# A change to a kernel

A Trainium2 kernel in Tile. Each change is traced through the code before it is run; then its result is given, and at the end why.

## The inputs

From the reference program:

~~~python
D_MODEL = 1024
BATCH = 1
SEQ = 2048
DEPTH = 1
DEC_BATCH = 8
DEC_SEQ = 8
PAST_LEN = 8192
PAGE_SIZE = 128
HEAD_DIM = 64
ATT_HEADS = 8
ATT_W = ATT_HEADS * HEAD_DIM
RWKV_HEADS = 8
RWKV_W = RWKV_HEADS * HEAD_DIM
MIX_W = ATT_W + RWKV_W
DIL_BRANCHES = ((128, 1), (512, 4), (2048, 16))
MAX_WINDOW = 2048
ROT_DIM = HEAD_DIM // 4
ROPE_THETA = 500000.0
DECAY_LORA = 64
AAA_LORA = 64
GATE_LORA = 128
RWKV_IN = 3 * RWKV_W + DECAY_LORA + AAA_LORA + GATE_LORA
IN_W = 3 * ATT_W + RWKV_IN
D_FF = 4 * D_MODEL
NORM_EPS = 1e-6
LNX_EPS = 64e-5
kernel_name = 'hybrid_dilated_attn_rwkv7_step'
_drawn_inputs = setup_inputs
def setup_inputs(seed: int = 0) -> dict:
    key = jax.random.key(seed)
    ks = jax.random.split(key, 32)
    f32 = jnp.float32
    nrm = lambda kk, shape, s: jax.random.normal(kk, shape, f32) * s
    WB = min(MAX_WINDOW, PAST_LEN)
    return {
        'x_prompt': nrm(ks[0], (BATCH, SEQ, D_MODEL), 1.0),
        'x_sample': nrm(ks[1], (DEC_BATCH, DEC_SEQ, D_MODEL), 1.0),
        'cache_k': nrm(ks[2], (DEPTH, DEC_BATCH, WB, ATT_HEADS, HEAD_DIM), 1.0),
        'cache_v': nrm(ks[3], (DEPTH, DEC_BATCH, WB, ATT_HEADS, HEAD_DIM), 1.0),
        'state_wkv': nrm(ks[4], (DEPTH, DEC_BATCH, RWKV_HEADS, HEAD_DIM, HEAD_DIM), 0.3),
        'state_shift': nrm(ks[5], (DEPTH, DEC_BATCH, RWKV_IN), 1.0),
        'c_prompt': nrm(ks[6], (BATCH, D_MODEL), 1.0),
        'c_sample': nrm(ks[7], (DEC_BATCH, D_MODEL), 1.0),
        'norm1_g': 1.0 + nrm(ks[8], (DEPTH, D_MODEL), 0.05),
        'norm2_g': 1.0 + nrm(ks[9], (DEPTH, D_MODEL), 0.05),
        'w_ada': nrm(ks[10], (DEPTH, D_MODEL, 6 * D_MODEL), 0.5 * D_MODEL ** -0.5),
        'b_ada': nrm(ks[11], (DEPTH, 6 * D_MODEL), 0.02),
        'w_in': nrm(ks[12], (DEPTH, D_MODEL, IN_W), D_MODEL ** -0.5),
        'w_out': nrm(ks[13], (DEPTH, MIX_W, D_MODEL), MIX_W ** -0.5),
        'mu': jax.random.uniform(ks[14], (DEPTH, RWKV_IN), f32),
        'w0': jax.random.uniform(ks[15], (DEPTH, RWKV_W), f32, -4.0, 1.0),
        'w2': nrm(ks[16], (DEPTH, DECAY_LORA, RWKV_W), 0.5 * DECAY_LORA ** -0.5),
        'a0': nrm(ks[17], (DEPTH, RWKV_W), 0.5),
        'a2': nrm(ks[18], (DEPTH, AAA_LORA, RWKV_W), 0.5 * AAA_LORA ** -0.5),
        'g2': nrm(ks[19], (DEPTH, GATE_LORA, RWKV_W), GATE_LORA ** -0.5),
        'k_k': 0.85 + nrm(ks[20], (DEPTH, RWKV_W), 0.1),
        'k_a': 1.0 + nrm(ks[21], (DEPTH, RWKV_W), 0.1),
        'r_k': nrm(ks[22], (DEPTH, RWKV_HEADS, HEAD_DIM), 0.1),
        'lnx_g': 1.0 + nrm(ks[23], (DEPTH, RWKV_W), 0.05),
        'lnx_b': nrm(ks[24], (DEPTH, RWKV_W), 0.02),
        'w_ff1': nrm(ks[25], (DEPTH, D_MODEL, D_FF), D_MODEL ** -0.5),
        'w_ff2': nrm(ks[26], (DEPTH, D_FF, D_MODEL), D_FF ** -0.5),
        'normf_g': 1.0 + nrm(ks[27], (D_MODEL,), 0.05),
    }
def setup_inputs(seed=0):
    import zlib
    import numpy as np
    out = dict(_drawn_inputs(seed))
    spreads = {}
    factors = {'cache_k': 3.057, 'lnx_g': 8.0, 'lnx_b': 34.024, 'norm2_g': 3.293}
    for name, (base, spread) in spreads.items():
        noise = np.random.default_rng([zlib.crc32(name.encode()), seed]).standard_normal(out[name].shape)
        drawn = base * np.exp(spread * noise) if base else spread * noise
        out[name] = __import__('jax').numpy.asarray(drawn.astype(out[name].dtype))
    for name, factor in factors.items():
        out[name] = (out[name] * factor).astype(out[name].dtype)
    return out
~~~

## The kernel

This version passes the check below. Parts that the changes do not touch are left out, as marked.

~~~python
from contextlib import ExitStack
from itertools import chain
import numpy as np
import concourse.bass as bass
import concourse.tile as tile
from concourse import mybir
F32 = mybir.dt.float32
F32R = mybir.dt.float32r
BF16 = mybir.dt.bfloat16
AF = mybir.ActivationFunctionType
ALU = mybir.AluOpType
AX = mybir.AxisListType
PSUM = bass.MemoryType.PSUM
DRAM = bass.MemoryType.DRAM
D = 1024
KD = 8
SEQ = 2048
NS = 64
NB = 8
HD = 64
ATT = 512
RIN = 1792
RB = 14
# ... lines 24 to 40 left out
def _consts():
# ... lines 42 to 48 left out
    c["masks"] = np.tile(np.concatenate([strict, incl], 1), (2, 1))
    b = (s // 8 == t // 8).astype(f)
    c["masks_s"] = np.tile(np.concatenate([strict * b, incl * b], 1), (2, 1))
# ... lines 52 to 61 left out
    c["rope"] = np.concatenate([np.cos(ang), np.sin(ang)], 1).astype(f)
# ... lines 63 to 88 left out
    c["maskb"] = ((np.arange(128) % 64)[:, None] // 8 == np.arange(8)[None]).astype(f)
# ... lines 90 to 105 left out
class Step:
    def __init__(self, tc, I, O):
        self.tc, self.nc, self.I, self.O = tc, tc.nc, I, O
# ... lines 109 to 111 left out
    def plan(self, t0, t1, n):
        self.pl = [t0, (t1 - t0) / n]
        self.tick()
    def tick(self):
        self.tc.cur_priority = (1 << 20) + int(100 * self.pl[0])
        self.pl[0] += self.pl[1]
    def pool(self, name, bufs=1, space=None):
# ... lines 119 to 121 left out
        nc, I = self.nc, self.I
# ... lines 123 to 139 left out
    def params(self, G, psp):
        nc = self.nc
        rows = {"b_ada": "bada", "norm1_g": "g1", "norm2_g": "g2n", "mu": "mu", "w0": "w0", "a0": "a0", "k_k": "k_k",
                "k_a": "k_a", "r_k": "r_k", "lnx_g": "lg", "lnx_b": "lb"}
        t = G.tile([128, 128], F32, name="prow", tag="prow")
        at, n = {}, 0
# ... lines 146 to 152 left out
        pt = psp.tile([128, 128], F32, name="prps", tag="tr")
# ... lines 154 to 165 left out
    def ada_c(self, G, psp):
        nc, c = self.nc, self.c
        cs = G.tile([72, 3, 128], F32, name="cs", tag="h32")
# ... lines 169 to 175 left out
        pt = psp.tile([128, 72], F32, name="cps", tag="tr")
# ... lines 177 to 186 left out
    def ada_part(self, m, G, psp, nk, load):
        nc = self.nc
        pt = psp.tile([128, 256], F32, name="mps", tag=self.ada_ps)
        for i in range(KD // nk):
            w = load(i)
            self.tc.cur_priority += ML
            for k in range(nk * i, nk * (i + 1)):
                for q in range(4):
                    nc.tensor.matmul(
                        pt[32 * q:32 * q + 32], self.cT[:, k], w[:, k - nk * i, 256 * q:256 * q + 256],
                        start=k == 0, stop=k == KD - 1, tile_position=(0, 32 * q),
# ... lines 198 to 200 left out
        ms = G.tile([128, 256], F32, name="ms", tag="pev")
# ... lines 202 to 205 left out
        sl = slice(8 * m, 8 * m + 8)
        nc.vector.tensor_tensor(
            self.ada[:, sl].rearrange("p (q h) i -> p h q i", h=2),
            mt[:, :, :, 0:9],
            self.bada[:, sl].rearrange("p (q h) -> p h q", h=2)[:, :, :, None].to_broadcast([128, 2, 4, 9]),
# ... lines 211 to 213 left out
    def ada_rest(self, G, psp):
        for m in range(2, 6):
            yield from self.ada_part(m, G, psp, 1, lambda i: self.ada_load(m, i, G, "stg", 1))
# ... lines 217 to 229 left out
    def norm_A(self, xt, rows, pool):
        nc = self.nc
        sq = pool.tile([128, D], BF16, name="sqj", tag=SQ if "rlu" in pool.b else "h32")
        st = pool.tile([128, 2], F32, name="st", tag="st")
        ss, rs = st[0:rows, 0:1], st[0:rows, 1:2]
        nc.scalar.activation(sq[0:rows], xt, AF.Square, accum_out=ss)
        nc.scalar.activation(rs, ss, AF.Ln, scale=1.0 / D, bias=self.eps[0:rows])
        nc.scalar.activation(rs, rs, AF.Exp, scale=-0.5)
        nc.scalar.activation(xt, xt, AF.Copy, scale=rs)
    def norm_B(self, xt, pool, rows, A, B, hhi, hlo, c0, sample, psp, pstag):
        nc = self.nc
        h32 = pool.tile([128, KD, 128], F32, name="h32", tag="h32")
        for hb in range(2):
            pt = psp.tile([128, 4, 128], F32, name="trps", tag=pstag)
            for k in range(4):
                kk = 4 * hb + k
                self.tc.cur_priority += TL
                nc.tensor.transpose(pt[:, k, 0:rows], xt[:, kk * 128:(kk + 1) * 128], self.ident[0:rows, 0:rows])
                self.tc.cur_priority -= TL
            if not sample:
                for k in range(4):
                    kk = 4 * hb + k
                    nc.vector.tensor_scalar(
                        h32[:, kk, 0:rows], pt[:, k, 0:rows], A[:, kk, 0:1], B[:, kk, 0:1], op0=ALU.mult, op1=ALU.add
                    )
            else:
                sl = slice(4 * hb, 4 * hb + 4)
                for k in range(4):
                    kk = 4 * hb + k
                    o = h32[:, kk, 0:rows].rearrange("p (b i) -> p b i", i=8)
# ... lines 260 to 268 left out
            sl = slice(4 * hb, 4 * hb + 4)
            hi, lo = hhi[:, sl, c0:c0 + rows], hlo[:, sl, c0:c0 + rows]
            nc.scalar.activation(hi, h32[:, sl, 0:rows], AF.Copy)
            eng = nc.vector if hb else nc.gpsimd
            eng.tensor_tensor(lo, h32[:, sl, 0:rows], hi.bitcast(F32), op=ALU.subtract)
        if NH:
            return
        hi, lo = hhi[:, :, c0:c0 + rows], hlo[:, :, c0:c0 + rows]
        nc.scalar.activation(hi, h32[:, :, 0:rows], AF.Copy)
        eng = nc.vector if (c0 // 128) % 2 else nc.gpsimd
        eng.tensor_tensor(lo, h32[:, :, 0:rows], hi.bitcast(F32), op=ALU.subtract)
# ... lines 280 to 287 left out
    def x_tile(self, j, X, norm=True):
        xt = X.tile([128, D], F32, name="xt", tag="xt")
        self.nc.sync.dma_start(xt, self.I["x_prompt"][0, 128 * j:128 * (j + 1)])
        if norm:
            self.norm_A(xt, 128, X)
        return xt
    def w_in(self, c0, G):
# ... lines 295 to 299 left out
        for h in range(2):
            sl = slice(128 * h, 128 * h + 128)
            sg = G.tile([128, KD, 128], F32, name="stg", tag="stg")
            src = self.I["w_in"][0][:, c0 + 128 * h:c0 + 128 * h + 128]
            nc.sync.dma_start(sg, src.rearrange("(k p) c -> p k c", p=128))
            self.split(hi[:, :, sl], lo[:, :, sl], sg)
        return hi, lo
    def in_stage(self, s, G, psg, x0=(), first=None):
        nc, I, O = self.nc, self.I, self.O
        last = s == SEQ // TS - 1
        T = TS + (NS if last else 0)
        t0 = s * TS
        NW = TS + NS
        hhi = G.tile([128, KD, NW], F32R, name="hhi", tag="hhi", bufs=1)
        hlo = G.tile([128, KD, NW], F32R, name="hlo", tag="hlo", bufs=1)
        xs = [(I["x_prompt"][0, t0 + 128 * j:t0 + 128 * (j + 1)], 128, False) for j in range(4)]
        if last:
            xs.append((I["x_sample"].rearrange("b i d -> (b i) d"), NS, True))
        pend = None
        for j, (src, rows, smp) in enumerate(xs + [(None, 0, False)]):
            if src is not None:
                if j < len(x0):
                    xt = x0[j]
                    if j > 1:
# ... lines 324 to 326 left out
                        self.norm_A(xt, rows, G)
                else:
                    xt = G.tile([128, D], F32, name="xt", tag="xt")[0:rows]
                    nc.sync.dma_start(xt, src)
                    self.norm_A(xt, rows, G)
                new = (xt, G, rows, self.A1, self.B1, hhi, hlo, 128 * j, smp, psg, "tr")
# ... lines 333 to 341 left out
        for pb in (6, 0, 1, 2, 3, 4, 5):
            cols = self.halves(T) if last or pb == 6 else [(0, TS)]
            hi, lo = wblock(3 * ATT + pb * 256)
            evs = [G.tile([128, NW], F32, name="pev", tag="pev", bufs=2) for _ in range(2)]
            for c0, n in cols:
                for h in range(2):
                    pt = psg.tile([128, 512], F32, name="mmps", tag="mm")
                    wsl = slice(128 * h, 128 * h + 128)
                    self.mm3(
# ... lines 351 to 353 left out
                        lambda k: hhi[:, k, c0:c0 + n],
                        lambda k: hlo[:, k, c0:c0 + n],
# ... lines 356 to 365 left out
        rope = G.tile([128, 5, 16], F32, name="rope", tag="rope", bufs=2)
        nc.sync.dma_start(rope[:, 0:4], I["rope"][t0:t0 + TS].rearrange("(j p) e -> p j e", p=128))
        if last:
            nc.sync.dma_start(rope[0:NS, 4], I["rope"][SEQ:SEQ + NS])
        for cb in range(6):
            hi, lo = wblock(cb * 256)
            kind, hh = cb // 2, (cb % 2) * 256
            for jp in range(3 if last else 2):
                nj, rows = (2, 128) if jp < 2 else (1, NS)
                pt = psg.tile([128, 2, 256], F32, name="mmps", tag="mm")
                for j in range(nj):
                    tok = slice(128 * (2 * jp + j), 128 * (2 * jp + j) + rows)
                    self.mm3(
                        pt[0:rows, j],
                        lambda k: hhi[:, k, tok],
                        lambda k: hlo[:, k, tok],
# ... lines 382 to 385 left out
                ev = G.tile([128, 2, 256], F32, name="qev", tag="pev", bufs=2)
                e = ev[0:rows, 0:nj]
                nc.scalar.activation(e, pt[0:rows, 0:nj], AF.Copy, scale=-0.125 if kind == 0 else 1.0)
                if kind < 2:
                    e4 = e.rearrange("p j (h e) -> p j h e", e=HD)
                    rp = rope[0:rows, 2 * jp:2 * jp + nj]
# ... lines 392 to 394 left out
                    rt = G.tile([128, 4, 64], F32, name="rt", tag="rt", bufs=2)
                    r4 = [rt[0:rows, i].rearrange("p (j h e) -> p j h e", h=4, e=8)[:, 0:nj] for i in range(4)]
# ... lines 397 to 408 left out
                        else O["k_win" if kind == 1 else "v_win"][0, 0].rearrange("t h e -> t (h e)")[r0:r0 + 256, hh:hh + 256]
                    )
                    nc.sync.dma_start(dst.rearrange("(j p) c -> p j c", p=128), ev)
                else:
                    dst = (
                        self.qd[SEQ:SEQ + NS, hh:hh + 256]
                        if kind == 0
                        else O["k_new" if kind == 1 else "v_new"][0].rearrange("b i h e -> (b i) (h e)")[:, hh:hh + 256]
                    )
                    nc.sync.dma_start(dst, e[:, 0])
    def rwkv_setup(self):
        nc, I, c = self.nc, self.I, self.vc
        def cst(key, shape, src=None):
            t = c.tile(shape, F32, name="r_" + key)
# ... lines 423 to 429 stand in the diff
        self.bones = self.bones_r.bitcast(F32)
        self.cent = c.tile([128, 128], F32R, name="cent")
        nc.vector.scalar_tensor_tensor(self.cent, self.bones, -1.0 / 64, self.ident, op0=ALU.mult, op1=ALU.add)
        self.wa2 = c.tile([128, ATT], F32, name="wa2")
        nc.sync.dma_start(self.wa2[0:64], I["w2"][0])
        nc.sync.dma_start(self.wa2[64:128], I["a2"][0])
        self.g2 = cst("g2", [128, ATT], I["g2"][0])
        self.om = c.tile([128, RB], F32, name="om")
        nc.vector.tensor_scalar(self.om, self.mu, -1.0, 1.0, op0=ALU.mult, op1=ALU.add)
        nc.vector.tensor_scalar(self.om[0:64, 12:13], self.om[0:64, 12:13], 2.0, None, op0=ALU.mult)
        nc.vector.tensor_scalar(self.mu[0:64, 12:13], self.mu[0:64, 12:13], 2.0, None, op0=ALU.mult)
        self.nkk = c.tile([128, 4], F32, name="nkk")
        nc.vector.tensor_scalar(self.nkk, self.k_k, -1.0, None, op0=ALU.mult)
# ... lines 443 to 448 left out
    def rw_load(self, V, g, r0, n, tag):
        nc = self.nc
        if g >= 0:
            raw = V.tile([128, n, 129], F32, name="raw", tag=tag)
            src = self.Pd[r0:r0 + n * 128]
            t0 = g * 128
            if g == 0:
                nc.gpsimd.memset(raw[:, :, 0:1], 0.0)
                nc.sync.dma_start(raw[:, :, 1:129], src[:, 0:128].rearrange("(k p) t -> p k t", p=128))
            else:
                nc.sync.dma_start(raw, src[:, t0 - 1:t0 + 128].rearrange("(k p) t -> p k t", p=128))
            return raw[:, :, 0:128], raw[:, :, 1:129]
        raw = V.tile([128, n, 8, 9], F32, name="raws", tag=tag)
        for k in range(n):
            rs = slice(r0 + k * 128, r0 + (k + 1) * 128)
            nc.sync.dma_start(raw[:, k, :, 1:9], self.Ps[rs].rearrange("p (b i) -> p b i", i=8))
        nc.vector.tensor_copy(raw[:, :, :, 0], self.shT[:, r0 // 128:r0 // 128 + n])
        return raw[:, :, :, 0:8], raw[:, :, :, 1:9]
    def rw_mix(self, V, g, b0, n, tag, out):
        nc = self.nc
        prev, cur = self.rw_load(V, g, 128 * b0, n, "raw")
# ... lines 470 to 484 left out
    def rw_elem(self, V, psv, g):
        nc = self.nc
        S = g < 0
        W, seg, nch = (64, 8, 1) if S else (128, 64, 2)
        ns = 4 * W // seg
        N = 4 * W
        def e2(name, dt=F32):
            return V.tile([128, 4, W], dt, name=name, tag="e2")
# ... lines 493 to 495 left out
        lm = V.tile([128, 2, W], F32, name="lm", tag="lm")
        self.rw_mix(V, g, 12, 2, "rawl", lm)
        sg = V.tile([128, 2, W], F32, name="sgl", tag="sgl")
        lt = V.tile([128, 2, W], F32, name="lt", tag="lm")
        self.sigmoid(sg, lm, lt)
        nc.vector.tensor_scalar(sg[0:64, 0], sg[0:64, 0], 2.0, -1.0, op0=ALU.mult, op1=ALU.add)
        r["gl"] = sg[:, 1]
        xx = V.tile([128, 2, 4, W], F32, name="xx", tag="xx")
        for i, (lo, src, bias) in enumerate(((0, sg, self.w0), (64, lm, self.a0))):
# ... lines 505 to 513 left out
            nc.vector.tensor_tensor(xx[:, i], pt, bias[:, :, None].to_broadcast([128, 4, W]), op=ALU.add)
        xt = V.tile([128, 2, 4, W], F32, name="xt2", tag="xx")
        f4 = lambda t: t.rearrange("p a h t -> p (a h t)")
        self.sigmoid(f4(xx), f4(xx), f4(xt))
        cum = fl(xt[:, 0])
        nc.vector.tensor_tensor_scan(cum, self.reset_s if S else self.reset, fl(xx[:, 0]), 0.0, op0=ALU.mult, op1=ALU.add)
        Dt = V.tile([128, ns, seg + 1], F32, name="Dt", tag="Dt")
        nc.vector.memset(Dt[:, :, 0:1], 1.0)
        nc.scalar.activation(Dt[:, :, 1:seg + 1], cum.rearrange("p (s i) -> p s i", i=seg), AF.Exp, scale=-CD)
        Di = fl(xx[:, 0])
        nc.scalar.activation(Di, cum, AF.Exp, scale=CD)
        a = xx[:, 1]
        mk = e2("mk")
        self.rw_mix(V, g, 4, 4, "raw", mk)
        sq = e2("sq")
        for hp in range(4):
            nc.scalar.activation(sq[:, hp], mk[:, hp], AF.Square, scale=self.k_k[:, hp:hp + 1])
        pt = psv.tile([128, 4, W], F32, name="ssps", tag="e")
        if "s" in FR:
            self.head_sums(pt, sq, e2("sqh", F32R), e2("sql", F32R), nc.vector)
        else:
            nc.tensor.matmul(fl(pt), self.bones, fl(sq), start=True, stop=True)
        kk, mr = e2("kk"), e2("mr")
# ... lines 537 to 549 left out
        F = V.tile([128, 4, nch, 128], F32, name="F", tag="F")
        bk = V.tile([128, 4, nch, 128], F32, name="bk", tag="bk")
        self.rw_mix(V, g, 0, 4, "raw", mr)
        sv = lambda t: t.rearrange("p h (s i) -> p (h s) i", i=64)
        Fv = F.rearrange("p h c t -> p (h c) t")
        Bv = bk.rearrange("p h c t -> p (h c) t")
        if S:
            al = F[:, :, 0, 0:64].rearrange("p h (b i) -> p h b i", i=8)
            rl = F[:, :, 0, 64:128].rearrange("p h (b i) -> p h b i", i=8)
            D4 = Dt.rearrange("p (h b) i -> p h b i", b=8)
# ... lines 560 to 564 left out
        else:
            nc.vector.tensor_tensor(Fv[:, :, 0:64], sv(kk), Dt[:, :, 0:64], op=ALU.mult)
            nc.vector.tensor_tensor(Fv[:, :, 64:128], sv(mr), Dt[:, :, 1:65], op=ALU.mult)
        nc.vector.scalar_tensor_tensor(kk, kk, -1.0, a, op0=ALU.mult, op1=ALU.mult)
        Dv = xx[:, 0].rearrange("p h (s i) -> p (h s) i", i=64)
        nc.vector.tensor_tensor(Bv[:, :, 0:64], sv(kk), Dv, op=ALU.mult)
        nc.vector.tensor_tensor(Bv[:, :, 64:128], sv(kp), Dv, op=ALU.mult)
        for hp in range(4):
            nc.vector.scalar_tensor_tensor(
                mr[:, hp], mr[:, hp], self.r_k[:, hp:hp + 1], kp[:, hp], op0=ALU.mult, op1=ALU.mult
            )
        mv = e2("mv")
        self.rw_mix(V, g, 8, 4, "raw", mv)
        r.update(F=F, bk=bk, mr=mr, mv=mv, Dt=Dt)
        return r
    def rw_mats(self, V, psv, r, nch, masks):
        nc = self.nc
        F, bk = r["F"], r["bk"]
        F1 = V.tile([128, 4, nch, 128], F32, name="F1", tag="F1")
        nc.sync.dma_start(F1[0:64], F[64:128])
        UV = V.tile([128, nch, 8, 64], F32, name="UV", tag="UV") if "UV" not in r else r["UV"]
# ... lines 586 to 592 stand in the diff
            for c in range(nch):
                for hp in range(4):
                    nc.tensor.transpose(pt[:, c, hp], bk[o:o + 64, hp, c], self.ident[o:o + 64, o:o + 64])
            nc.scalar.activation(bkT[:, :, 4 * par:4 * par + 4], pt, AF.Copy)
        for c in range(nch):
            pt = psv.tile([128, 4, 128], F32, name="vtps", tag="e")
            for hp in range(4):
                nc.tensor.transpose(pt[0:64, hp], r["mv"][:, hp, 64 * c:64 * c + 64], self.ident)
            nc.scalar.activation(
                UV[64:128, c].rearrange("p h e -> p (h e)"), pt[0:64].rearrange("p h e -> p (h e)"), AF.Copy
            )
            for par in (1, 0):
                o = 64 * par
                pt = psv.tile([128, 4, 128], F32, name="aps", tag="e")
                for hp in range(4):
# ... lines 608 to 618 stand in the diff
        nc, mr, mv = self.nc, r["mr"], r["mv"]
        W = mr.shape[2]
        fl = lambda t: t.rearrange("p h t -> p (h t)")
        pt = psv.tile([128, 4, W], F32, name="bops", tag="e")
        if "b" in FR or "B" in FR:
            hl = [V.tile([128, 4, W], F32R, name=n, tag="e2") for n in ("bnh", "bnl")]
            self.head_sums(pt, mr, *hl, nc.gpsimd if "B" in FR else nc.vector)
        else:
            nc.tensor.matmul(fl(pt), self.bones, fl(mr), start=True, stop=True)
        r["bv"] = bv = V.tile([128, 4, W], F32, name="bv", tag="bv")
        nc.vector.tensor_tensor(bv, pt, mv, op=ALU.mult)
    def rw_solve(self, V, psv, r, nch):
        nc = self.nc
        AT = r["AT"]
        nu = nch * 8
        L = 2 * nu
        R = 128 // L
# ... lines 636 to 642 stand in the diff
        T = sol[:, 1024:1280].rearrange("p (j i) -> p j i", i=32)
        tmp = sol[:, 1280:1376]
        TZ = sol[:, 0:64 * nu].rearrange("p (b u j) -> p b u j", b=2, j=32)
        nc.sync.dma_start(
            sol[:, 0:1024], dA.rearrange("u b s t -> (u b) (s t)")[None].to_broadcast([R, L, 1024])
        )
        nc.gpsimd.memset(sol[:, 1024:1280], 0.0)
        for g in range(4):
            nc.gpsimd.memset(sol[32 * g:32 * g + 32, 1024 + g:1280:36], 1.0)
        for s in range(31):
            m, n = 31 - s, s // 4 + 1
            t3 = tmp[:, 0:m * n].rearrange("p (j i) -> p j i", i=m)
            nc.vector.tensor_tensor(
                t3,
                A[:, s:s + 1, s + 1:32].to_broadcast([128, n, m]),
                T[:, 0:n, s:s + 1].to_broadcast([128, n, m]),
                op=ALU.mult,
            )
            nc.vector.tensor_tensor(T[:, 0:n, s + 1:32], T[:, 0:n, s + 1:32], t3, op=ALU.add)
        nc.sync.dma_start(dT, sol[0:dT.shape[0], 1024:1280])
        dv = dT.rearrange("(g x u b) (j i) -> g x b j u i", x=R // 4, u=nu, b=2, i=32)
# ... lines 664 to 676 stand in the diff
            nc.tensor.matmul(pz[64:96, u], TZ[96:128, 0, u], AT[96:128, u, 32:64], start=True, stop=True, tile_position=(96, 64))
        nc.scalar.activation(AT[64:96, :, 32:64], pz[64:96], AF.Copy)
    def rw_chunk(self, V, psv, r, c, nxt, po):
        nc = self.nc
        F, F1, bkT, AT, AO, UV, DC = (r[k] for k in ("F", "F1", "bkT", "AT", "AO", "UV", "DC"))
        unit = lambda h: (c * 2 + h % 2) * 4 + h // 2
        Fh = lambda h: (F1 if h % 2 else F)[:, h // 2, c]
        odd = lambda t, q: t.rearrange("p (k q) e -> p q k e", q=2)[:, q]
        px = psv.tile([128, 4, 64], F32, name="px", tag="c")
        for h in range(8):
            o = 64 * (h % 2)
            nc.tensor.matmul(
                px[o:o + 64, h // 2], Fh(h)[:, 0:64], UV[:, c, h], start=True, stop=True, tile_position=(0, o)
            )
        for h in range(8):
            o = 64 * (h % 2)
            nc.tensor.matmul(
                po[o:o + 64, h // 2, 64 * c:64 * c + 64], UV[:, c, h], Fh(h)[:, 64:128],
                start=c == 0 and h < 2, stop=False, tile_position=(0, o),
            )
        xs = V.tile([128, 8, 64], F32, name="xs", tag="xs")
        x4 = xs.rearrange("p (q k) e -> p q k e", q=2)
        s0 = xs[0:64]
# ... lines 700 to 702 left out
        nc.gpsimd.tensor_tensor(s0, UV[0:64, c], dcb, op=ALU.mult)
        pu = psv.tile([128, 4, 64], F32, name="pu", tag="c")
        for h in range(8):
            o = 64 * (h % 2)
            nc.tensor.matmul(
                pu[o:o + 64, h // 2], AT[64:128, unit(h)], x4[64:128, h % 2, h // 2],
                start=True, stop=True, tile_position=(64, o),
            )
        for q in range(2):
            nc.scalar.activation(odd(UV[0:64, c], q), pu[64 * q:64 * q + 64], AF.Copy)
        ps = psv.tile([128, 4, 64], F32, name="psS", tag="c")
        for h in range(8):
            o = 64 * (h % 2)
            nc.tensor.matmul(
                ps[o:o + 64, h // 2], bkT[:, c, (h % 2) * 4 + h // 2], UV[:, c, h],
                start=True, stop=True, tile_position=(0, o),
# ... lines 719 to 724 left out
        for h in range(8):
            o = 64 * (h % 2)
            nc.tensor.matmul(
                po[o:o + 64, h // 2, 64 * c:64 * c + 64], UV[0:64, c, h], AO[:, unit(h)],
                start=False, stop=c == 1 and h >= 6, tile_position=(0, o),
            )
    def rw_out(self, V, psv, r, W, c0, po, extra=None):
        nc = self.nc
        fl = lambda t: t.rearrange("p h t -> p (h t)")
        def e2(name, dt=F32):
            return V.tile([128, 4, W], dt, name=name, tag="e2")
        hr, lr, xc, rs = e2("hi", F32R), e2("lo", F32R), e2("xc"), e2("rs")
# ... lines 737 to 767 left out
        for hp in range(4):
            h1 = slice(hp, hp + 1)
            nc.vector.scalar_tensor_tensor(xc[:, hp], xc[:, hp], self.lg[:, h1], r["bv"][:, hp], op0=ALU.mult, op1=ALU.add)
            nc.vector.scalar_tensor_tensor(xc[:, hp], xc[:, hp], self.lb[:, h1], pg[:, hp], op0=ALU.add, op1=ALU.mult)
        nc.sync.dma_start(self.mixd[512:1024, c0:c0 + W].rearrange("(k p) t -> p k t", p=128), xc)
    def rwkv_window(self, w, V, psv):
        nc = self.nc
        g0 = 4 * w
        nxt = self.rw_elem(V, psv, g0)
        UV = V.tile([128, 2, 8, 64], F32, name="UV", tag="UV")
        if w == 0:
            nc.vector.memset(UV[0:64, 0], 0.0)
        else:
            nc.vector.tensor_copy(UV[0:64, 0], self.state)
        for g in range(g0, g0 + 4):
            if g > g0:
                self.tick()
            r = nxt
            r["UV"] = UV
            DC = V.tile([128, 2, 8], F32, name="DC", tag="DC")
            for par in range(2):
                for c in range(2):
                    for o in (0, 64) if par else (0,):
                        nc.gpsimd.tensor_copy(
                            DC[o:o + 64, c].rearrange("p (k q) -> p k q", q=2)[:, :, par],
                            r["Dt"][64 * par:64 * par + 64, :, 64].rearrange("p (k c) -> p k c", c=2)[:, :, c],
                        )
            r["DC"] = DC
            self.rw_mats(V, psv, r, 2, self.masks)
            self.rw_solve(V, psv, r, 2)
            if g < g0 + 3:
                nxt = self.rw_elem(V, psv, g + 1)
                UV = V.tile([128, 2, 8, 64], F32, name="UV", tag="UV")
                out = UV[0:64, 0]
            else:
                out = self.state
            po = psv.tile([128, 4, 128], F32, name="ops", tag="p")
            self.rw_chunk(V, psv, r, 0, r["UV"][0:64, 1], po)
            self.rw_chunk(V, psv, r, 1, out, po)
            self.rw_out(V, psv, r, 128, 128 * g, po)
        if w == 3:
            S = self.state
            pt = psv.tile([128, 4, 64], F32, name="stps", tag="e")
            for hp in range(4):
                nc.tensor.transpose(pt[:, hp], S[:, 2 * hp:2 * hp + 2].rearrange("p h e -> p (h e)"), self.ident[0:64, 0:64])
            so = V.tile([128, 4, 64], F32, name="so", tag="e2")
            nc.vector.tensor_copy(so, pt)
            nc.sync.dma_start(self.O["wkv_prompt"][0, 0].rearrange("(k q) i j -> (q i) k j", q=2), so)
    def att_setup(self):
        nc, I, c = self.nc, self.I, self.vc
# ... lines 818 to 829 left out
    def att_window(self, w, hp, V, psv):
# ... lines 831 to 863 left out
        w1 = lambda t: t.rearrange("p (i r a) -> p i r a", r=4, i=4)
        for d, e in ((qs1, qs), (ql1, ql)):
            nc.vector.tensor_copy(w1(d[:, 0]), v1(e[:, 0]))
            nc.scalar.activation(w1(d[:, 1]), v1(e[:, 1]), AF.Copy)
# ... lines 868 to 942 left out
        def values(j0, jb, pT):
            for j, (_, v, out) in enumerate(jb):
                o = 64 * (j % 2)
                nc.tensor.matmul(
                    out[o:o + 64], v[:, o:o + 64], pT[:, j],
                    start=j0 + j < 2, stop=j0 + j >= len(jobs) - 2, tile_position=(0, o),
# ... lines 949 to 968 left out
        pl = psv.tile([128, 512], F32, name="plps", tag="x")
        for r in range(4):
            for h in range(2):
                o = 64 * h
                nc.tensor.matmul(
                    pl[o:o + 64, 128 * r:128 * r + 128], l2[:, h, r:r + 1].to_broadcast([128, 64]), self.ident,
                    start=True, stop=True, tile_position=(0, o),
                )
        rl = V.tile([128, 512], F32, name="rl", tag="rl")
        nc.scalar.activation(rl, pl, AF.Copy)
        at = V.tile([128, 512], F32, name="at", tag="at")
# ... lines 980 to 982 left out
    def rwkv_sample(self, V, psv):
        nc, I, O = self.nc, self.I, self.O
        ident = self.ident
        st = V.tile([8, RIN], F32, name="st8", tag="st8")
        nc.sync.dma_start(st, I["state_shift"][0])
        pt = psv.tile([128, RB, 8], F32, name="shps", tag="x")
        for k in range(RB):
            nc.tensor.transpose(pt[:, k], st[:, 128 * k:128 * k + 128], ident[0:8, 0:8])
        self.shT = V.tile([128, RB, 8], F32, name="shT", tag="shT")
        nc.vector.tensor_copy(self.shT, pt)
        pl = V.tile([128, RB, NS], F32, name="pl", tag="pl")
        nc.sync.dma_start(pl, self.Ps.rearrange("(k p) t -> p k t", p=128))
        ll = V.tile([128, RB, 8], F32, name="ll", tag="ll")
        nc.vector.tensor_copy(ll, pl.rearrange("p k (b i) -> p k b i", i=8)[:, :, :, 7])
        so = V.tile([8, RIN], F32, name="so8", tag="st8")
        for k0 in range(0, RB, 4):
            n = min(4, RB - k0)
            pt = psv.tile([8, 4, 128], F32, name="slps", tag="x")
            for k in range(n):
                nc.tensor.transpose(pt[:, k], ll[:, k0 + k], ident)
            nc.vector.tensor_copy(so[:, 128 * k0:128 * (k0 + n)], pt[:, 0:n].rearrange("p k c -> p (k c)"))
        nc.sync.dma_start(O["shift_sample"][0], so)
        self.reset_s = V.tile([128, 256], F32, name="reset_s", tag="reset_s")
        nc.vector.memset(self.reset_s, 1.0)
        nc.vector.memset(self.reset_s[:, ::8], 0.0)
        maskb = V.tile([128, 8], F32, name="maskb", tag="maskb")
        nc.sync.dma_start(maskb, I["maskb"])
        S0 = V.tile([64, 8, 8, 64], F32, name="S0", tag="S0")
        sw = I["state_wkv"][0].rearrange("b (k q) i j -> (q i) b k j", q=2)
        for b in range(8):
            sl = V.tile([128, 4, 64], F32, name="sl", tag="sl")
            nc.sync.dma_start(sl, sw[:, b])
            pt = psv.tile([64, 4, 128], F32, name="s0ps", tag="x")
            for hp in range(4):
# ... lines 1017 to 1023 stand in the diff
        unit = lambda h: (h % 2) * 4 + h // 2
        xo = V.tile([128, 4, 2, 64], F32, name="xo", tag="xo")
        pt = psv.tile([128, 4, 2, 64], F32, name="xops", tag="x")
        for h in range(8):
            o = 64 * (h % 2)
            for b in range(8):
                nc.tensor.matmul(
                    pt[o:o + 64, h // 2, :, 8 * b:8 * b + 8],
                    S0[:, b, h],
                    Fh(h)[0:64].rearrange("p (a t) -> p a t", a=2)[:, :, 8 * b:8 * b + 8],
                    start=True,
                    stop=True,
                    tile_position=(0, o),
                )
        nc.vector.tensor_copy(xo, pt)
        xs = V.tile([128, 8, 64], F32, name="xs", tag="xs")
        xv = xs.rearrange("p (k q) i -> p k q i", q=2)
        for par in range(2):
            o = 64 * par
            pt = psv.tile([64, 4, 64], F32, name="xtps", tag="x")
            for hp in range(4):
                nc.tensor.transpose(pt[:, hp], xo[o:o + 64, hp, 0], ident[o:o + 64, o:o + 64])
            nc.vector.tensor_copy(xv[64:128, :, par], pt)
        px = psv.tile([128, 8, 64], F32, name="px", tag="c")
        for h in range(8):
            nc.tensor.matmul(px[0:64, h], Fh(h)[64:128, 0:64], UV[64:128, 0, h], start=True, stop=True, tile_position=(64, 0))
        nc.vector.tensor_tensor(xs[64:128], px[0:64], xs[64:128], op=ALU.add)
        pu = psv.tile([128, 8, 64], F32, name="pu", tag="c")
        for h in range(8):
            nc.tensor.matmul(pu[0:64, h], AT[64:128, unit(h)], xs[64:128, h], start=True, stop=True, tile_position=(64, 0))
        nc.vector.tensor_copy(UV[0:64, 0], pu[0:64])
        for k in range(2):
            po = psv.tile([128, 4, 64], F32, name="ops", tag="p")
            for h in range(8):
                o = 64 * (h % 2)
                lhs, rhs = (UV[0:64, 0, h], AO[:, unit(h)]) if k else (UV[64:128, 0, h], Fh(h)[64:128, 64:128])
                nc.tensor.matmul(po[o:o + 64, h // 2], lhs, rhs, start=True, stop=True, tile_position=(64 - 64 * k, o))
            if k == 0:
                nc.vector.tensor_tensor(xo[:, :, 1], po, xo[:, :, 1], op=ALU.add)
        DC = V.tile([64, 8, 8], F32, name="DCs", tag="DCs")
        for par in range(2):
            nc.gpsimd.tensor_copy(
                DC.rearrange("p b (k q) -> p k q b", q=2)[:, :, par],
                r["Dt"][64 * par:64 * par + 64, :, 8].rearrange("p (k b) -> p k b", b=8),
            )
        for h in range(8):
            um = V.tile([128, 8, 64], F32, name="um", tag="um")
            nc.vector.tensor_tensor(
                um, UV[:, 0, h:h + 1].to_broadcast([128, 8, 64]), maskb[:, :, None].to_broadcast([128, 8, 64]), op=ALU.mult
            )
            ps = psv.tile([64, 8, 64], F32, name="snps", tag="x")
            nc.tensor.matmul(ps.rearrange("p b i -> p (b i)"), bkT[:, 0, unit(h)], um.rearrange("p b i -> p (b i)"), start=True, stop=True)
            nc.vector.tensor_tensor(S0[:, :, h], ps, S0[:, :, h], op=ALU.add)
            nc.vector.tensor_tensor(S0[:, :, h], S0[:, :, h], DC[:, :, h, None].to_broadcast([64, 8, 64]), op=ALU.mult)
        ow = O["wkv_sample"][0].rearrange("b (k q) i j -> (q i) b k j", q=2)
        for b in range(8):
            pt = psv.tile([128, 4, 64], F32, name="swps", tag="x")
            for hp in range(4):
                nc.tensor.transpose(pt[:, hp], S0[:, b, 2 * hp:2 * hp + 2].rearrange("p q i -> p (q i)"), ident[0:64, 0:64])
            sl = V.tile([128, 4, 64], F32, name="sl", tag="sl")
            self.evac(sl, pt)
            nc.sync.dma_start(ow[:, b], sl)
        self.rw_out(V, psv, r, 64, SEQ, po, extra=xo)
    def att_sample(self, V, psv):
        nc, I, O = self.nc, self.I, self.O
# ... lines 1089 to 1110 left out
        at = V.tile([128, 4, NS], F32, name="ats", tag="ats")
# ... lines 1112 to 1115 left out
        for b in range(8):
# ... lines 1117 to 1132 left out
            for i, (c0, n) in enumerate(((0, 512), (512, 512), (1024, 256))):
                pt = psv.tile([128, 512], F32, name="ssps", tag="e")
                for hp in range(4):
                    nc.tensor.matmul(
                        pt[32 * hp:32 * hp + 32, 0:n], qb[:, hp, b], kT[:, hp, c0:c0 + n],
                        start=True, stop=True, tile_position=(0, 32 * hp),
                    )
                if i == 2:
                    for hp in range(4):
                        nc.tensor.matmul(
                            pt[32 * hp:32 * hp + 32, 256:264], qb[:, hp, b], kn[:, hp, 8 * b:8 * b + 8],
                            start=True, stop=True, tile_position=(0, 32 * hp),
# ... lines 1145 to 1167 left out
            for j in range(11):
                rw = 128 if j < 10 else 8
                v = vts[j] if j < 10 else vn
                for hp in range(4):
                    nc.tensor.matmul(
                        po[32 * hp:32 * hp + 32], pT[0:rw, j, 32 * hp:32 * hp + 32], v[0:rw, 128 * hp:128 * hp + 128],
                        start=j == 0, stop=j == 10, tile_position=(0, 32 * hp),
# ... lines 1175 to 1207 left out
    def wload(self, src, n, G):
        nc = self.nc
        nk = 1024 // n
        sg = G.tile([128, nk, n], F32, name="stg", tag="stg")
# ... lines 1212 to 1217 left out
    def mlp_tiles(self, T, H):
        hhi = H.tile([128, KD, T], F32R, name="h2hi", tag="h2h", bufs=1)
        hlo = H.tile([128, KD, T], F32R, name="h2lo", tag="h2l", bufs=1)
        return hhi, hlo
    def halves(self, T):
        return [(0, 256), (256, T - 256)] if T > 320 else [(0, T)]
    def mlp_mix(self, tiles, bufs, G):
        nc = self.nc
        hhi, hlo = bufs[0:2]
# ... lines 1227 to 1233 left out
        for c0, t0, n in runs:
            nk = min(KD, 1024 // n)
            for k in range(0, KD, nk):
                sg = G.tile([128, nk, n], F32, name="stg", tag="stg")
# ... lines 1238 to 1241 left out
                self.split(hhi[:, k:k + nk, c0:c0 + n], hlo[:, k:k + nk, c0:c0 + n], sg, eng)
    def mlp_prep(self, tiles, bufs, P, G, psg):
        nc, I = self.nc, self.I
        hhi, hlo, acc = bufs
        T = sum(n for _, n, _ in tiles)
# ... lines 1247 to 1249 left out
        for c0, n in self.halves(T):
            if c0:
                self.tick()
            for ob in range(KD):
                hi, lo = self.wload(I["w_out"][0][:, 128 * ob:128 * ob + 128], 128, G)
                pt = psg.tile([128, 512], F32, name="mmps", tag="mm")
                self.mm3(
                    pt[:, 0:n], lambda k: hi[:, k], lambda k: lo[:, k],
                    lambda k: hhi[:, k, c0:c0 + n], lambda k: hlo[:, k, c0:c0 + n], KD,
# ... lines 1259 to 1265 left out
            for tk, rows, s in part + [(0, 0, False)]:
                if rows:
                    xt = self.resid(acc, c, rows, xs_(tk, rows, s), P, psg)
                    nc.sync.dma_start(self.x2d[tk:tk + rows], xt)
                    self.norm_A(xt, rows, P)
                    new = (xt, P, rows, self.A2, self.B2, hhi, hlo, c, s, psg, "tr")
# ... lines 1272 to 1275 left out
    def mlp_ff(self, tiles, bufs, P, G, psg):
        nc, I, O = self.nc, self.I, self.O
        hhi, hlo, acc = bufs
        T = sum(n for _, n, _ in tiles)
# ... lines 1280 to 1286 left out
        def ff1(fbs, cols):
            W = []
# ... lines 1289 to 1293 left out
            for c0, n in cols:
                for hi, lo, hd in W:
                    hh, hl = hd[:, 0], hd[:, 1]
                    pt = psg.tile([128, 512], F32, name="mmps", tag="mm")
                    self.mm3(
                        pt[:, 0:n], lambda k: hi[:, k], lambda k: lo[:, k],
                        lambda k: hhi[:, k, c0:c0 + n], lambda k: hlo[:, k, c0:c0 + n], KD,
# ... lines 1301 to 1332 left out
        for tk, rows, s in tiles:
            xt = self.resid(acc, c, rows, self.x2d[tk:tk + rows], P, psg)
            yt = P.tile([128, D], F32, name="yt", tag="h32")
            st = P.tile([128, 2], F32, name="st", tag="st")
            ss, rs = st[0:rows, 0:1], st[0:rows, 1:2]
            nc.scalar.activation(yt[0:rows], xt, AF.Square, accum_out=ss)
            nc.scalar.activation(rs, ss, AF.Ln, scale=1.0 / D, bias=self.eps[0:rows])
            nc.scalar.activation(rs, rs, AF.Exp, scale=-0.5)
            nc.vector.scalar_tensor_tensor(yt[0:rows], xt, rs, gf[0:rows], op0=ALU.mult, op1=ALU.mult)
            nc.sync.dma_start(ys_(tk, rows, s), yt[0:rows])
            c += rows
    def resid(self, acc, c, rows, src, G, psg):
        nc = self.nc
        xt = G.tile([128, D], F32, name="xt", tag="xt")[0:rows]
        nc.sync.dma_start(xt, src)
        for hb in range(2):
# ... lines 1349 to 1353 left out
            sl = slice(512 * hb, 512 * hb + 512)
            nc.vector.tensor_tensor(xt[:, sl], pt[0:rows].rearrange("p k c -> p (k c)"), xt[:, sl], op=ALU.add)
        return xt
class Tags:
    def __init__(self, pool, bufs):
        self.p, self.b, self.alias = pool, bufs, {}
    def tile(self, shape, dt, name, tag, bufs=None):
        tag = self.alias.get(tag, tag)
        return self.p.tile(shape, dt, name=name, tag=tag, bufs=bufs or self.b[tag])
def tile_hybrid_step(tc, I, O):
    nc = tc.nc
    S = Step(tc, I, O)
    S.setup()
    S.solve_eng = nc.vector
    S.x2d = S.dr.tile([SEQ + NS, D], F32, name="x2d")
    psg = S.pool("psg", 2, PSUM)
    psv = PTags(S.pool("psv", 1, PSUM))
    left = lambda name: tc.tile_pool(name=name, bufs=1, side="left", reuse_waits="tile")
    right = lambda name: tc.tile_pool(name=name, bufs=1, side="right", reuse_waits="tile")
    vs = ExitStack()
    S.vc = vs.enter_context(right("vconst"))
    S.state = S.vc.tile([64, 8, 64], F32, name="state")
# ... lines 1376 to 1382 stand in the diff
    S.ada_c(G, psg)
    S.ada_ps = "mm"
    par = S.params(X, psg)
    wa = []
    for i in range(8):
        wa.append(S.ada_load(i // 4, i % 4, X, "wada", 2))
        if i == 3:
            x0 = [S.x_tile(j, X) for j in range(2)]
        run(par, 2)
    w0 = S.w_in(3 * ATT + 6 * 256, G)
    x0 += [S.x_tile(j, X, False) for j in range(2, 4)]
    for m in range(2):
        full(S.ada_part(m, G, psg, 2, lambda i: wa[4 * m + i]))
# ... lines 1396 to 1408 stand in the diff
            for hp in range(4):
                if hp:
                    S.tick()
                S.att_window(w, hp, V, psv)
    def sample():
# ... lines 1414 to 1420 stand in the diff
            S.tick()
            S.att_sample(
                Tags(p, dict(mask_s=1, qb=1, kn=1, qst=1, ats=1, ksT=1, kst=4, vst=12, vn=2, ss=1, ms4=2, lsum=2, psT=1, obs=1)),
                psv,
            )
    pt = lambda a, n: [(a + 128 * i, 128, False) for i in range(n)]
    gs = [pt(512 * w, 4) for w in range(3)] + [pt(1536, 2) + [(SEQ, NS, True)], pt(1792, 2)]
    MG = dict(h2h=1, h2l=1, acc=1, wh=3, wl=3, stg=2, hid=NHID, st=4, rlu=2)
    gm = ExitStack()
    M = {}
    for tok in ORDER.split():
        tok, _, at = tok.partition("@")
        t0, t1 = (float(t) for t in at.split("-"))
        if tok[0] in "ipfm":
            t0, t1 = t0 - GL, t1 - GL
        S.plan(t0, t1, dict(r=4, a=4, s=2, i=14, m=1, p=2, f=8)[tok[0]])
        if tok[0] == "i":
# ... lines 1438 to 1440 left out
            S.in_stage(w, G, psg, *((x0, w0) if w == 0 else ()))
# ... lines 1442 to 1449 left out
            if w == 3:
                gin.close()
                G = Tags(gm.enter_context(left("gm")), MG)
                G.alias.update(h32="hid", xt="hid")
# ... lines 1454 to 1460 left out
        elif tok[0] == "m":
            w = int(tok[1])
            if w == len(gs) - 1:
                vs.close()
                X = Tags(gm.enter_context(right("last")), {**MG, "hid": 5, "stg": 3, "wh": 4, "wl": 4, "rlu": 2})
                X.alias.update(h32="hid", xt="hid")
                B = S.mlp_tiles(sum(n for _, n, _ in gs[w]), X)
                G = X
# ... lines 1469 to 1483 left out
    def tile(self, shape, dt, name, tag, bufs=None):
        return self.other.get(tag, self.base).tile(shape, dt, name, tag, bufs)
class PTags:
    def __init__(self, pool):
        self.p, self.n = pool, 0
    def tile(self, shape, dt, name, tag):
        if tag == "x":
            tag = "eec"[self.n % 3]
            self.n += 1
        return self.p.tile(shape, dt, name=name, tag=tag, bufs=dict(e=2, c=1, p=1)[tag])
_INS = [
    "x_prompt", "x_sample", "cache_k", "cache_v", "state_wkv", "state_shift", "c_prompt", "c_sample",
    "norm1_g", "norm2_g", "w_ada", "b_ada", "w_in", "w_out", "mu", "w0", "w2", "a0", "a2", "g2",
# ... lines 1497 to 1510 left out
def kernel(**inputs):
# ... lines 1512 to 1514 left out
    arrays, I, O = {}, {}, {}
    for name in _INS + list(_CONST):
        a = np.ascontiguousarray(_CONST[name] if name in _CONST else inputs[name])
        arrays[f"in_{name}_dram"] = a
        I[name] = nc.dram_tensor(f"in_{name}_dram", a.shape, mybir.dt.from_np(a.dtype), kind="ExternalInput").ap()
# ... lines 1520 to 1525 left out
~~~

## The check

Each version is built for the chip and then run in the instruction-level simulator with its race detector on. The run must end, and the outputs must be finite and agree with the reference within bounds. A version can fail by a data race, a semaphore race, a deadlock, NaN or inf, wrong values, a read of memory that it has not written, or a refusal by the build. The simulator fills memory that was never written with NaN and refuses most reads of bytes that still belong to an earlier tile. Tile gives a tile its slot at its first write; tiles of one tag take their slots in the order in which the code first writes them, while other ready work may be reordered; a deadlock over slots is found when the kernel is built.

## Change 1, to the kernel above

~~~diff
--- before.py
+++ after.py
@@ -423,7 +423,6 @@
             nc.sync.dma_start(t, I[key] if src is None else src)
             return t
         self.masks = cst("masks", [128, 128])
-        self.masks_s = cst("masks_s", [128, 128])
         self.reset = cst("reset", [128, 512])
         self.bones_r = c.tile([128, 128], F32R, name="bones_r")
         nc.gpsimd.dma_start(self.bones_r, I["bones"])
@@ -586,7 +585,6 @@
         r["UV"] = UV
         bkT = V.tile([128, nch, 8, 64], F32, name="bkT", tag="bkT")
         AT = V.tile([128, nch * 8, 64], F32, name="AT", tag="AT")
-        AO = V.tile([64, nch * 8, 64], F32, name="AO", tag="AO")
         for par in range(2):
             o = 64 * par
             pt = psv.tile([128, nch, 4, 64], F32, name="btps", tag="e")
@@ -608,11 +606,11 @@
                     nc.tensor.matmul(pt[:, hp], bk[o:o + 64, hp, c], F[o:o + 64, hp, c], start=True, stop=True)
                 u = (c * 2 + par) * 4
                 mb = lambda lo, a, n: masks[lo:lo + 64, None, a:a + n].to_broadcast([64, 4, n])
-                nc.vector.tensor_tensor(AT[0:64, u:u + 4], pt[0:64, :, 0:64], mb(0, 0, 64), op=ALU.mult)
-                nc.vector.tensor_tensor(AO[:, u:u + 4], pt[0:64, :, 64:128], mb(0, 64, 64), op=ALU.mult)
+                nc.vector.tensor_tensor(AT[64:128, u:u + 4], pt[0:64, :, 0:64], mb(0, 0, 64), op=ALU.mult)
+                nc.vector.tensor_tensor(AT[0:64, u:u + 4], pt[0:64, :, 64:128], mb(0, 64, 64), op=ALU.mult)
                 dst = (F1 if par else F)[64:128, :, c]
                 nc.vector.tensor_tensor(dst, pt[64:128], mb(64, 0, 128), op=ALU.mult)
-        r.update(F1=F1, bkT=bkT, AT=AT, AO=AO)
+        r.update(F1=F1, bkT=bkT, AT=AT, AO=AT[0:64])
         if BO == 0:
             self.rw_bonus(V, psv, r)
     def rw_bonus(self, V, psv, r):
@@ -636,7 +634,7 @@
         dA = self.dr.tile([nu, 2, 32, 32], F32, name="dA", tag="dA", bufs=3)
         for b in range(2):
             o = 32 * b
-            nc.sync.dma_start(dA[:, b].rearrange("u s t -> s u t"), AT[o:o + 32, :, o:o + 32])
+            nc.sync.dma_start(dA[:, b].rearrange("u s t -> s u t"), AT[64 + o:96 + o, :, o:o + 32])
         dT = self.dr.tile([128, 256], F32, name="dT", tag="dT", bufs=3)
         sol = V.tile([128, 1376], F32, name="sol", tag="sol", bufs=1)
         A = sol[:, 0:1024].rearrange("p (i j) -> p i j", j=32)
@@ -664,13 +662,13 @@
         for b in range(2):
             for g in range(4):
                 nc.sync.dma_start(AT[64 + 32 * b + g:96 + 32 * b:4, :, 32 * b:32 * b + 32], dv[g, 0, b])
-        nc.vector.transpose(TZ[0:32, 0], AT[64:96, :, 0:32])
+        nc.vector.transpose(TZ[64:96, 0], AT[64:96, :, 0:32])
         if BO == 1:
             self.rw_bonus(V, psv, r)
         nc.vector.memset(AT[96:128, :, 0:32], 0.0)
         pz = psv.tile([128, nu, 32], F32, name="zps", tag="c")
         for u in range(nu):
-            nc.tensor.matmul(pz[96:128, u], AT[0:32, u, 32:64], TZ[0:32, 0, u], start=True, stop=True, tile_position=(0, 96))
+            nc.tensor.matmul(pz[96:128, u], AT[64:96, u, 32:64], TZ[64:96, 0, u], start=True, stop=True, tile_position=(64, 96))
         nc.scalar.activation(TZ[96:128, 0], pz[96:128], AF.Copy)
         pz = psv.tile([128, nu, 32], F32, name="zps", tag="c")
         for u in range(nu):
@@ -1017,7 +1015,9 @@
                 nc.tensor.transpose(pt[:, hp], sl[:, hp], ident)
             self.evac(S0[:, b].rearrange("p (k q) i -> p k (q i)", q=2), pt)
         r = self.rw_elem(V, psv, -1)
-        self.rw_mats(V, psv, r, 1, self.masks_s)
+        masks = V.tile([128, 128], F32, name="masks_s", tag="masks_s")
+        nc.sync.dma_start(masks, I["masks_s"])
+        self.rw_mats(V, psv, r, 1, masks)
         self.rw_solve(V, psv, r, 1)
         F, F1, bkT, AT, AO, UV = (r[k] for k in ("F", "F1", "bkT", "AT", "AO", "UV"))
         Fh = lambda h: (F1 if h % 2 else F)[:, h // 2, 0]
@@ -1376,7 +1376,7 @@
     gin = ExitStack()
     G = Tags(
         gin.enter_context(left("gin")),
-        dict(hhi=1, hlo=1, stg=2, xt=2, h32=3, st=4, w0=2, w1=2, pev=2, rope=2, rt=2),
+        dict(hhi=1, hlo=1, stg=2, xt=2, h32=2, st=4, w0=2, w1=2, pev=2, rope=2, rt=2),
     )
     start = ExitStack()
     X = Tags(start.enter_context(right("start")), dict(wada=8, xt=4, h32=1, st=4, prow=1))
@@ -1396,13 +1396,13 @@
     S.ada_ps = "tr"
     S.A1, S.B1 = S.mod(0, 1, S.g1, "A1")
     RW = dict(
-        raw=2, rawl=1, e2=8, F=2, bk=1, F1=1, bkT=1, AT=1, AO=1, UV=2, xx=2, Dt=1, lm=2, sgl=2, bv=1, xs=1,
+        raw=2, rawl=1, e2=8, F=2, bk=1, F1=2, bkT=2, AT=2, UV=2, xx=2, Dt=1, lm=2, sgl=2, bv=2, xs=1,
         DC=2, sol=1,
     )
     AT = dict(V1=2, V2=2, kT=1, qs=2, ql=2, qt=2, m1=9, s1=2, s2=2, pT=2, rl=1, at=1)
     def rwkv(w):
         with right(f"rw{w}") as p:
-            S.rwkv_window(w, Tags(p, RW), psv)
+            S.rwkv_window(w, Tags(p, {**RW, "e2": 7, "bv": 1} if w == 3 else RW), psv)
     def att(w):
         with right(f"at{w}") as p:
             V = Tags(p, {**AT, "V1": 1, "V2": 1} if w == 3 else AT)
@@ -1414,7 +1414,7 @@
         with right("rws") as p:
             b = {k: 1 for k in RW}
             b.update(
-                e2=13, UV=1, st8=1, shT=1, pl=1, ll=1, reset_s=1, maskb=1, S0=1, sl=2, xo=1, DCs=1, um=2, lm=2, xx=2,
+                e2=13, UV=1, st8=1, shT=1, pl=1, ll=1, reset_s=1, maskb=1, masks_s=1, S0=1, sl=2, xo=1, DCs=1, um=2, lm=2, xx=2,
             )
             S.rwkv_sample(Tags(p, b), psv)
         with right("ats") as p:
~~~

### Trace

1. Hunks in order.
- `rwkv_setup`: the `vconst` tile `masks_s` goes (512 bytes per partition).
- `rw_mats`: tile `AO` goes. The strict product moves to `AT[64:128]` and the inclusive product to `AT[0:64]`, with `AO=AT[0:64]` in `r`.
- `rw_solve`: the `dA` DMA reads `AT[64 + o:96 + o, :, o:o + 32]`. The transpose writes `TZ[64:96, 0]`. The first `pz` matmul uses partitions 64 to 95 and `tile_position=(64, 96)`.
- `rwkv_sample`: a local `masks_s` tile and its DMA.
- `gin`: `h32` goes from 3 to 2.
- `RW`: `AO` dropped; `F1`, `bkT`, `AT`, `bv` get 2 slots. Window 3 takes `e2=7, bv=1`. The sample dictionary gains `masks_s=1`.

2. Is the mask product legal and complete? For nch=2 the trips are c=0,1 and par=1,0, with u = 4, 0, 12, 8, four units each, so all 16 units are filled in both halves. Inputs are PSUM `pt[0:64, :, 0:64]` and SBUF `masks[0:64]`; the output starts at partition 64. Only one input is in PSUM and only one in SBUF, so the two-SBUF-input quadrant hazard does not arise. The existing `xs[64:128], px[0:64], xs[64:128]` add already mixes these start partitions. Sample, nch=1: u = 4, 0 fill 8 units. Closed.

3. Does T overwrite an A block that is still needed? Before the solve, A occupies rows 64 to 127:
- A11 at `AT[64:96, :, 0:32]`
- A12 at `AT[64:96, :, 32:64]`
- A22 at `AT[96:128, :, 32:64]`

The DMA for b=0 reads rows 64:96, columns 0:32 (A11). For b=1, o=32, it reads rows 96:128, columns 32:64 (A22). T comes back through `AT[64 + 32 * b + g:96 + 32 * b:4, :, 32 * b:32 * b + 32]`. With b=0 the rows are 64+g, 68+g, up to 92+g, columns 0:32; with b=1 the rows start at 96+g, columns 32:64. Those are exactly the blocks already copied out, and A12 is untouched. The write also depends on the chain dA to `sol` to `T` to `dT` to `dv`, so it cannot precede the reads; Tile adds the waits on overlapping accesses besides. Closed.

4. Is A12 read before its replacement? The first `pz` matmul takes `AT[64:96, u, 32:64]`. ScalarE then copies `pz[96:128]` to `TZ[96:128, 0]`; the second matmul reads that, and only then does `nc.scalar.activation(AT[64:96, :, 32:64], pz[64:96], AF.Copy)` write. Data dependence orders the last write after every A12 read. The memset of `AT[96:128, :, 0:32]` touches neither A12 nor T22. Closed.

5. Does the algebra keep its meaning? `TZ[64:96, 0, u]` holds T11 transposed. lhsT = A12 with K equal to row s at partition 64+s gives A12ᵀT11ᵀ = (T11·A12)ᵀ at PSUM partitions 96:128. As lhsT of the second matmul against T22 it yields T11·A12·T22, as before. Both operands of the first start at partition 64 and the output at 96, which matches `(64, 96)`; the Trainium skill's TensorE page requires the position to agree with those starts. Closed.

6. Is `TZ[64:96, 0]` free to write? For nu=16 it is columns 0:512 of `sol`, where the broadcast A lived. The 31 trips (s=0: m=31, n=1; s=15: m=16, n=4; s=30: m=1, n=8) read `A` before the `dT` store of columns 1024:1280, and the transpose waits on `dv` derived from that. The source has 32-row, 32-column blocks, 16 of them, in one quadrant. Closed.

7. Could the moved row tile collide in PSUM? `zps` is 16·32·4 = 2048 bytes, one bank, tag `c` with one slot. The first group uses row tile 64 and column tile 96. The second, row tile 96, starts only after ScalarE has evacuated the first, both by data and by the slot. Every unit has `start=True` and nothing accumulates, so clearing bits is harmless. Closed.

8. Consumers of the halves: `pu` uses `AT[64:128, unit(h)]`, now holding T in full (T11, T12, zero, T22). `po` uses `UV[0:64, c, h], AO[:, unit(h)]`, with AO at partitions 0:64 and row tile 0. No step of the solve writes rows 0:64. The sample uses the same names, its k=1 row tile being 64 − 64 = 0. Closed.

9. `masks_s` in the sample: `I["masks_s"]` is still declared from `_CONST`, the DMA writes all of [128, 128] before `rw_mats` reads it, and the tag is in `b`. Another use of `self.masks_s` does not appear in the printed lines.

10. Slots. More buffers loosen the waits for a slot of their own tag. `cs`, of tag `h32`, is consumed in `ada_c`. Does `e2=7` deadlock in window 3? Printed order in an element pass is mk, sq, optional sqh and sql, kk, mr, then mv; `rw_out` of the previous chunk adds hi, lo, xc, rs. `rw_out`'s tiles can take the slot of kk, whose last use is in the same `rw_elem`. The live mr, kp, mv plus four make seven. Lines 537 to 549 and 737 to 767 are left out, so a further allocation cannot be excluded.

11. Space. Window: −4096 (AO) + 3·4096 (F1, bkT, AT) + 2048 (bv) = +10240; with −4096 of h32 and −512 of masks the net is +5632. Window 3: 6144 − 512 = +5632. The sample pool shrinks by 2048 − 512. Summed from visible shapes, `gin` is about 101600 bytes and `rw` about 91700, against about 212,800; `vconst` shows about 10 KB. The remaining constants are left out, so the total cannot be formed; what is visible fits.

12. Forecast: the riskiest new access is T landing on A's own rows, closed by the disjoint A12 block and the dA-to-dv chain. The residual risks are SBUF space and a hidden eighth `e2` tile; neither follows from printed code. A pass is expected.

Verdict before the run: it passes the check (chance of passing: 80 in 100).

### Result

The version passed the check.

## Why change 1 passed

A near version deadlocked:

~~~text
DeadlockException: Deadlock detected!
Tile Dt_19858 (needed by I-19859, InstMemset from kernel.py::521) is waiting for a slot of tag 'Dt' (without tag= or offset=, a tile's tag is its name) of pool 'rw3' (bufs=1); all of that tag's slots are held by Dt_19544.
Tile lt_19517 (needed by I-19518, InstActivation from kernel.py::161) is waiting for a slot of tag 'lm' of pool 'rw3' (bufs=1); all of that tag's slots are held by lm_19509.
Tile raw_19824 (needed by I-19825, InstDMACopy from kernel.py::459) is waiting for a slot of tag 'raw' (without tag= or offset=, a tile's tag is its name) of pool 'rw3' (bufs=2); all of that tag's slots are held by raw_19587, raw_19607.
[cut]
~~~

From that version to this one:

~~~diff
--- before.py
+++ after.py
@@ -424,5 +424,4 @@
             return t
         self.masks = cst("masks", [128, 128])
-        self.masks_s = cst("masks_s", [128, 128])
         self.reset = cst("reset", [128, 512])
         self.bones_r = c.tile([128, 128], F32R, name="bones_r")
@@ -1017,5 +1016,7 @@
             self.evac(S0[:, b].rearrange("p (k q) i -> p k (q i)", q=2), pt)
         r = self.rw_elem(V, psv, -1)
-        self.rw_mats(V, psv, r, 1, self.masks_s)
+        masks = V.tile([128, 128], F32, name="masks_s", tag="masks_s")
+        nc.sync.dma_start(masks, I["masks_s"])
+        self.rw_mats(V, psv, r, 1, masks)
         self.rw_solve(V, psv, r, 1)
         F, F1, bkT, AT, AO, UV = (r[k] for k in ("F", "F1", "bkT", "AT", "AO", "UV"))
@@ -1402,5 +1403,5 @@
     def rwkv(w):
         with right(f"rw{w}") as p:
-            S.rwkv_window(w, Tags(p, {**RW, "e2": 6, "lm": 1} if w == 3 else RW), psv)
+            S.rwkv_window(w, Tags(p, {**RW, "e2": 7, "bv": 1} if w == 3 else RW), psv)
     def att(w):
         with right(f"at{w}") as p:
@@ -1414,5 +1415,5 @@
             b = {k: 1 for k in RW}
             b.update(
-                e2=13, UV=1, st8=1, shT=1, pl=1, ll=1, reset_s=1, maskb=1, S0=1, sl=2, xo=1, DCs=1, um=2, lm=2, xx=2,
+                e2=13, UV=1, st8=1, shT=1, pl=1, ll=1, reset_s=1, maskb=1, masks_s=1, S0=1, sl=2, xo=1, DCs=1, um=2, lm=2, xx=2,
             )
             S.rwkv_sample(Tags(p, b), psv)
~~~

The likeliest place to break was the window-3 pool, whose slot counts the change trims with `{**RW, "e2": 7, "bv": 1}`. That line leaves `lm` at 2 from `RW`.

In `rw_elem`, `lm` is filled by `rw_mix`. `lt` then takes the same tag, and `self.sigmoid(sg, lm, lt)` writes it while `lm` still has a reader in the loop entry `(64, lm, self.a0)`. Two slots let both exist. The near version set `"e2": 6, "lm": 1`. Its message shows `lt_19517` waiting in `rw3` with the only slot held by `lm_19509`. Likely the activation that first writes `lt` also reads `lm`, so it waits for a slot that its own input holds, closing the cycle; the body of `sigmoid` is left out. The `Dt` and `raw` waits are likely downstream. Whether `e2=6` alone would deadlock is not run.

`bv` at 1 drains, since its value is read in `rw_out` before the next chunk's `rw_mats`.

The solve holds because T returns over blocks already copied to `dA`, while `AT[64:96, :, 32:64]` stays until the second `pz` product is evacuated. Matmul operands start at 64 or 96 with the matching `tile_position`.

On a chip. No chip run of this version is shown, and a pass in the simulator leaves that open.

The trace in hindsight. Steps 3 to 8 decided the data side. Step 10 decided the slots, but looked only at `h32` and `e2`; it never tested the `lm`/`lt` pair that the near version broke, nor `bv=1`.

Step 10 is false in "The live mr, kp, mv plus four make seven": the last printed read of `kp` is the `mr` product inside `rw_elem`, before `mv`, so two live plus four make six.

Recounted and sound: +10240, +5632, 2048-byte `zps`, about 101600 and 91700 bytes. Step 10 rested on left-out lines, step 11 on an unformed total, step 9 on unseen uses of `self.masks_s`. The pass settles space, slots and that name.

To carry over. When a change trims slot counts for one window's pool, check for each trimmed tag whether a second tile of that tag is written while the first still has a later reader, as with `lm` and `lt` here.
